# A change to a kernel

A Trainium2 kernel in Tile. Each change is traced through the code before it is run; then its result is given, and at the end why.

## The inputs

From the reference program:

~~~python
D_MODEL = 1024
BATCH = 1
SEQ = 512
DEPTH = 2
GRID_W = 64
CTX_LEN = 256
RET_HEADS = 4
RET_DK = 64
RET_DV = 128
RET_CHUNK = 128
RET_QK_W = RET_HEADS * RET_DK
RET_V_W = RET_HEADS * RET_DV
NA_HEADS = 8
NA_DH = 64
NA_KH = 8
NA_KW = 16
NA_W = NA_HEADS * NA_DH
MLA_HEADS = 8
MLA_Q_RANK = 256
MLA_KV_RANK = 256
MLA_NOPE = 64
MLA_ROPE = 32
MLA_DV = 64
MLA_V_W = MLA_HEADS * MLA_DV
D_FF = 4 * D_MODEL
ROPE_BASE = 10000.0
Q_BLOCK = 128
EPS = 1e-5
DEEPNORM_ALPHA = (2 * DEPTH) ** 0.25
DEEPNORM_BETA = (8 * DEPTH) ** -0.25
IN_SPLITS = (RET_QK_W, RET_QK_W, RET_V_W, RET_V_W, RET_V_W, NA_W, NA_W, NA_W,
             MLA_Q_RANK, MLA_KV_RANK, MLA_ROPE, D_MODEL, D_MODEL, D_MODEL)
IN_WIDTH = sum(IN_SPLITS)
kernel_name = 'hybrid_retention_natten_mla_dit_block'
_drawn_inputs = setup_inputs
def setup_inputs(seed: int = 0) -> dict:
    key = jax.random.key(seed)
    ks = jax.random.split(key, 24)
    f32 = jnp.float32
    L = DEPTH
    D = D_MODEL
    def nrm(k, shape, s):
        return s * jax.random.normal(k, shape, f32)
    base_decay = -(5.0 + jnp.arange(RET_HEADS, dtype=f32)) * float(np.log(2.0))
    return {
        'x': nrm(ks[0], (BATCH, SEQ, D), 1.0),
        'c': nrm(ks[1], (BATCH, D), 1.0),
        'ctx': nrm(ks[2], (BATCH, CTX_LEN, D), 1.0),
        'c_ctx': nrm(ks[3], (D,), 1.0),
        'w_ada': nrm(ks[4], (L, D, 6 * D), 0.5 * D ** -0.5),
        'b_ada': nrm(ks[5], (L, 6 * D), 0.01),
        'w_in': nrm(ks[6], (L, D, IN_WIDTH), D ** -0.5),
        'ret_log_decay': base_decay + nrm(ks[7], (L, 2, RET_HEADS), 0.1),
        'ret_gn_gain': 1.0 + nrm(ks[8], (L, RET_V_W), 0.02),
        'na_rpb': nrm(ks[9], (L, NA_HEADS, 2 * NA_KH - 1, 2 * NA_KW - 1), 0.1),
        'mla_q_norm': 1.0 + nrm(ks[10], (L, MLA_Q_RANK), 0.02),
        'mla_w_qup': nrm(ks[11], (L, MLA_Q_RANK, MLA_HEADS * (MLA_NOPE + MLA_ROPE)), MLA_Q_RANK ** -0.5),
        'mla_kv_norm': 1.0 + nrm(ks[12], (L, MLA_KV_RANK), 0.02),
        'mla_w_kvup': nrm(ks[13], (L, MLA_KV_RANK, MLA_HEADS * (MLA_NOPE + MLA_DV)), MLA_KV_RANK ** -0.5),
        'w_branch_ret': nrm(ks[14], (L, RET_V_W, D), DEEPNORM_BETA * RET_V_W ** -0.5),
        'w_branch_na': nrm(ks[15], (L, NA_W, D), DEEPNORM_BETA * NA_W ** -0.5),
        'w_branch_mla': nrm(ks[16], (L, MLA_V_W, D), DEEPNORM_BETA * MLA_V_W ** -0.5),
        'w_out': nrm(ks[17], (L, D, D), DEEPNORM_BETA * D ** -0.5),
        'w_ff1': nrm(ks[18], (L, D, D_FF), D ** -0.5),
        'w_ff2': nrm(ks[19], (L, D_FF, D), DEEPNORM_BETA * D_FF ** -0.5),
        'ln_gain': 1.0 + nrm(ks[20], (L, 2, D), 0.02),
        'ln_bias': nrm(ks[21], (L, 2, D), 0.01),
    }
def setup_inputs(seed=0):
    import zlib
    import numpy as np
    out = dict(_drawn_inputs(seed))
    spreads = {}
    factors = {'ctx': 5.032,
     'c_ctx': 4.182,
     'b_ada': 6.997,
     'ret_log_decay': 26.352,
     'ret_gn_gain': 8.0,
     'na_rpb': 64.0,
     'mla_q_norm': 8.0,
     'mla_w_qup': 8.0,
     'mla_kv_norm': 8.0,
     'mla_w_kvup': 5.608,
     'w_branch_na': 5.199,
     'w_branch_mla': 5.796,
     'ln_bias': 2.685}
    for name, (base, spread) in spreads.items():
        noise = np.random.default_rng([zlib.crc32(name.encode()), seed]).standard_normal(out[name].shape)
        drawn = base * np.exp(spread * noise) if base else spread * noise
        out[name] = jnp.asarray(drawn.astype(out[name].dtype))
    for name, factor in factors.items():
        out[name] = (out[name] * factor).astype(out[name].dtype)
    return out
~~~

## The kernel

This version passes the check below. Parts that the changes do not touch are left out, as marked.

~~~python
import math
from contextlib import ExitStack
import concourse.bass as bass
import concourse.tile as tile
from concourse import mybir
from concourse._compat import with_exitstack
F32 = mybir.dt.float32
F32R = mybir.dt.float32r
BF16 = mybir.dt.bfloat16
AF = mybir.ActivationFunctionType
ALU = mybir.AluOpType
AX = mybir.AxisListType.X
PSUM = bass.MemoryType.PSUM
DEPTH = 2
D = 1024
KT = D // 128
NX = 512
NZ = 256
GW = 64
EPS = 1e-5
ALPHA = (2 * DEPTH) ** 0.25
NEG = -1.0e30
MLA_SCALE = 96.0 ** -0.5
N_DBL = 30
N_SGL = 13
N_PT = 2
N_FT = 3
N_IDLE = 16
N_PIN = 38
OPEN_SPARE = True
OPEN_W = 1024
OPEN_ACT = True
N_W = 3
W_DVE = 512
PACE = (0.5, 0.67, 0.3, 0.4, 1.0)
WANT = ((4.0, 2.0, 4.0), (4.0, 2.0, 4.0))
class Units:
    def __init__(self):
        self.index = {}
        self.blocks = []
    def add(self, key, block):
        self.index[key] = len(self.blocks)
        self.blocks.append(block)
OFF = {}
# ... lines 45 to 70 left out
    def fm(w):
        k = w.shape[0] // 128
        return w.reshape(k, 128, w.shape[1]).transpose(1, 0, 2).reshape(128, -1)
# ... lines 74 to 76 left out
        def put(key, block):
            out[idx[(l,) + key], :, : block.shape[1]] = block
# ... lines 79 to 113 left out
SP_BADA, SP_GN, SP_QN, SP_KN, SP_LNG, SP_LNB, SP_LD = 0, 48, 52, 54, 56, 72, 88
SP_N = 96
# ... lines 116 to 118 left out
    def col(v):
        return v.reshape(-1, 128).T
# ... lines 121 to 129 left out
NA_START = (0, 8, 24, 32)
# ... lines 131 to 143 left out
TAB_N = 9
def tables():
    import numpy as np
    def ang(rot):
        t = np.arange(NX)
        n = rot // 4
        inv = (np.float32(10000.0) ** (-2.0 * np.arange(n, dtype=np.float32) / np.float32(rot // 2))).astype(np.float32)
        row, col = (t // GW).astype(np.float32), (t % GW).astype(np.float32)
        a = np.concatenate([row[:, None] * inv, col[:, None] * inv], axis=-1).astype(np.float32)
        return np.cos(a).T.astype(np.float32), np.sin(a).T.astype(np.float32)
# ... lines 154 to 173 left out
class Fill:
    def __init__(self):
        self.urgent = []
        self.jobs = []
        self.credit = 0.0
    def step(self):
        for queue in (self.urgent, self.jobs):
            while queue:
                c = next(queue[0], None)
                if c is not None:
                    return c
                queue.pop(0)
        return None
    def feed(self, want):
        self.credit += want
        while self.credit > 0:
            c = self.step()
            if c is None:
                self.credit = 0.0
                return
            self.credit -= c
    def finish(self, gen):
        if gen in self.urgent:
            self.urgent.remove(gen)
        for _ in gen:
            pass
    def rest(self):
        while self.step() is not None:
            pass
class Pending:
    def __init__(self):
        self.queue = []
    def add(self, gen):
        self.queue.append(gen)
    def step(self):
        while self.queue:
            if next(self.queue[0], "end") != "end":
                return
            self.queue.pop(0)
    def rest(self):
        while self.queue:
            self.step()
def cost(columns):
    return columns / 2400.0
@with_exitstack
def block_kernel(ctx, tc, xT, zT, cond, wu, sp, bias, tab, out):
    nc = tc.nc
    IDX = unit_index()
    const = ctx.enter_context(tc.tile_pool(name="const", bufs=1))
    dbls = ctx.enter_context(tc.tile_pool(name="dbls", bufs=N_DBL))
    sgls = ctx.enter_context(tc.tile_pool(name="sgls", bufs=N_SGL))
    pts_ = ctx.enter_context(tc.tile_pool(name="pts", bufs=N_PT))
    fts = ctx.enter_context(tc.tile_pool(name="fts", bufs=N_FT))
    wraw = ctx.enter_context(tc.tile_pool(name="wraw", bufs=3))
    graw = ctx.enter_context(tc.tile_pool(name="graw", bufs=1))
    wsp = ctx.enter_context(tc.tile_pool(name="wsp", bufs=N_W))
    small = ctx.enter_context(tc.tile_pool(name="small", bufs=4))
    dram = ctx.enter_context(tc.tile_pool(name="dram", bufs=1, space=bass.MemoryType.DRAM))
    ps_d = ctx.enter_context(tc.tile_pool(name="ps_d", bufs=3, space=PSUM))
    ps_s = ctx.enter_context(tc.tile_pool(name="ps_s", bufs=1, space=PSUM))
    ps_t = ctx.enter_context(tc.tile_pool(name="ps_t", bufs=1, space=PSUM))
    ps_o = ctx.enter_context(tc.tile_pool(name="ps_o", bufs=1, space=PSUM))
    count = [0]
    def nm(s):
        count[0] += 1
        return f"{s}_{count[0]}"
    def dbl(s="d"):
        return dbls.tile([128, 1024], F32, tag="dbl", name=nm(s))
    def sgl(s="s"):
        return sgls.tile([128, 512], F32, tag="sgl", name=nm(s))
    def ft(s="f"):
        return fts.tile([128, 512], F32, tag="ft", name=nm(s))
    def bank_d():
        return ps_d.tile([128, 512], F32, tag="pd", name=nm("pd"))
    def bank_s():
        return ps_s.tile([128, 1024], F32, tag="pss", name=nm("pss"))
    def bank_t():
        return ps_t.tile([128, 1024], F32, tag="pst", name=nm("pst"))
    def bank_o():
        return ps_o.tile([128, 512], F32, tag="pso", name=nm("pso"))
    class Turns:
        def __init__(self, alloc):
            self.alloc, self.left = alloc, []
        def __call__(self):
            if not self.left:
                t = self.alloc()
                self.left = [t[:, :512], t[:, 512:]]
            return self.left.pop(0)
    def tiny(n=4):
        return small.tile([128, 8], F32, tag="tiny", bufs=12, name=nm("tiny"))[:, :n]
    def R(ap):
        return ap.bitcast(F32R)
    act, dve, pool, pe, sync = nc.scalar, nc.vector, nc.gpsimd, nc.tensor, nc.sync
    fill, pend = Fill(), Pending()
    hooks = []
    def hi_of(dst, src, scale=1.0):
        act.activation(R(dst), src, AF.Copy, scale=scale)
    def lo_of(dst, src, hi, eng=None):
        (eng or dve).tensor_tensor(R(dst), src, hi, op=ALU.subtract)
    pins = [N_PIN]
    def fetch_in(dst, src):
        i = sync.dma_start(dst, src)
        if pins[0] > 0:
            pins[0] -= 1
            tc.keep_in_program_order(i)
    spt = []
    for l in range(DEPTH):
        t = const.tile([128, SP_N], F32, name=f"sp{l}")
        sync.dma_start(t, sp[l])
        spt.append(t)
    ctab = const.tile([128, 136], F32, name="ctab")
    sync.dma_start(ctab, tab[7, :, :136])
    ident = ctab[:, :128]
    half = const.tile([128, 4], F32, name="half")
    dve.memset(half, -0.5)
    ones = const.tile([128, 1], F32, name="ones")
    dve.memset(ones, 1.0 / D)
    def load(*key, spare=False):
        raw = dbl("wraw") if spare else wraw.tile([128, 1024], F32, tag="wraw", name=nm("wraw"))
        fetch_in(raw, wu[IDX[key]])
        return raw
    def weight(*key, own=False, spare=False, w_dve=W_DVE):
        raw = load(*key, spare=spare)
        if own:
            w = (dbl("w"), dbl("w"))
        else:
            t = wsp.tile([128, 2, 1024], F32, tag="wsp", name=nm("wsp"))
            w = (t[:, 0], t[:, 1])
        hi_of(w[0], raw)
        for eng, cols in ((dve, slice(0, w_dve)), (pool, slice(w_dve, 1024))):
            if cols.start < cols.stop:
                lo_of(w[1][:, cols], raw[:, cols], w[0][:, cols], eng)
        return w
    def weight_part(key, off, n):
        raw = sgl("wpr")[:, :n]
        fetch_in(raw, wu[IDX[key]][:, off : off + n])
        w = (dbl if n > 256 else sgl)("wp").rearrange("p (t n) -> p t n", t=2)
        w = (w[:, 0, :n], w[:, 1, :n])
        hi_of(w[0], raw)
        lo_of(w[1], raw, w[0])
        return w
    def mm3(ps, a, b, start, stop):
        pe.matmul(ps, R(a[0]), R(b[0]), start=start, stop=False)
        pe.matmul(ps, R(a[0]), R(b[1]), start=False, stop=False)
        pe.matmul(ps, R(a[1]), R(b[0]), start=False, stop=stop)
    def cut(pair, cols):
        return (pair[0][:, cols], pair[1][:, cols])
    def fm(ps, w, off, h, ks, nk):
        for k in ks:
            o = off + 128 * k
            mm3(ps, cut(w, slice(o, o + 128)), h[k], k == 0, k == nk - 1)
    def fm_groups(w, off, groups, nk):
        r = []
        for h, n in groups:
            p = bank_d()[:, :n]
            fm(p, w, off, h, range(nk), nk)
            r.append(p)
        return r
    mods = [const.tile([128, 48, 2], F32, name=f"mod{l}") for l in range(DEPTH)]
    MOD_ADJUST = ((0, 1), (1, 1), (0, 0.5 / ALPHA), (0, 1), (1, 1), (0, 1.0 / ALPHA))
    def conditioning():
        ts = [pts_.tile([128, 1536], F32, tag="pt", name=nm("cond")) for _ in range(2)]
        for i, t in enumerate(ts):
            c = t[:, :D]
            sync.dma_start(c, cond[i : i + 1, :].partition_broadcast(128))
            h = dbl("cth")
            act.activation(h, c, AF.Tanh, scale=0.5)
            dve.scalar_tensor_tensor(c, h, 1.0, c, ALU.add, ALU.mult)
        return [t[:, :D] for t in ts] + [ts[0][:, D:].bitcast(BF16)]
    def modulation(l, c, raw, cs, pinned=False, shared=()):
        for t in shared:
            h = dbl("prod")
# ... lines 346 to 356 left out
    class Paced:
        def __init__(self, gen):
            self.gen, self.credit = gen, 0.0
        def step(self, rate):
            self.credit += rate
            while self.credit >= 1.0:
                self.credit -= 1.0
                next(self.gen, None)
        def rest(self):
            for _ in self.gen:
                pass
    def modulations(units, cs):
        def fetch(u):
            t = graw.tile([128, 1024], F32, tag="graw", name=nm("graw"))
            sync.dma_start(t, wu[IDX[u[0], "ada", u[1]]])
            return t
        units = list(units)
        raw = fetch(units[0])
# ... lines 375 to 380 left out
    def mod(l, kind, f, tok):
        return mods[l][:, 8 * kind + f, tok : tok + 1]
    def halves(t, n):
        return [t[:, i * n : (i + 1) * n] for i in range(t.shape[-1] // n)]
    def new_operand(n, nk):
        if n == 512:
            return [tuple(halves(dbl("op"), 512)) for _ in range(nk)]
        if nk == 1:
            return [tuple(halves(sgl("op"), 256))]
        r = []
        for _ in range(nk // 2):
            a = halves(dbl("op"), 256)
            r += [(a[0], a[1]), (a[2], a[3])]
        return r
    def new_tiles(n, nk):
        r = []
        while len(r) < nk:
            r += halves(dbl("t"), n)
        return r[:nk]
    def split_into(pair, src, eng=None):
        hi_of(pair[0], src)
        lo_of(pair[1], src, pair[0], eng)
    def affine_split(pair, src, scale, shift, eng, by_act=False):
        t = sgl("mh")[:, : src.shape[-1]]
        if by_act:
            act.activation(t, src, AF.Identity, scale=scale, bias=shift)
        else:
            dve.tensor_scalar(t, src, scale, shift, op0=ALU.mult, op1=ALU.add)
        act.activation(R(pair[0]), src, AF.Identity, scale=scale, bias=shift)
        lo_of(pair[1], t, pair[0], eng)
    def transposed(src, nkt, ps):
        for k in range(nkt):
            pe.transpose(ps[:, 128 * k : 128 * k + 128], src[:, 128 * k : 128 * k + 128], ident)
        v = ps[:, : 128 * nkt].rearrange("p (k q) -> p k q", q=128)
        t = pts_.tile([128, 1536], F32, tag="pt", name=nm("pt"))[:, : 256 * nkt].rearrange("p (k q) -> p k q", q=256)
        for a in range(0, nkt, 4):
            n = min(4, nkt - a)
            hi_of(t[:, a : a + n, 0:128], v[:, a : a + n])
            lo_of(t[:, a : a + n, 128:256], v[:, a : a + n], t[:, a : a + n, 0:128])
        return [t[:, k] for k in range(nkt)]
    def soft(p, src, nmax, scale):
        s = tiny(2)
        act.activation(p, src, AF.Exp, bias=nmax, scale=scale, accum_out=s[:, 0:1])
        dve.reciprocal(s[:, 1:2], s[:, 0:1])
        dve.tensor_scalar(p, p, s[:, 1:2], 0.0, op0=ALU.mult, op1=ALU.add)
    def weighted(o, vts, pts):
        n = len(vts)
        for k in range(n):
            pe.matmul(o, R(vts[k]), R(pts[k]), start=k == 0, stop=k == n - 1)
    def gather_o(t, o, nblk):
        v = o[:, : 256 * nblk].rearrange("p (b q) -> p b q", q=256)
        tmp = sgl("go")[:, : 128 * nblk].rearrange("p (b q) -> p b q", q=128)
        act.activation(tmp, v[:, :, 128:256], AF.Copy)
        dve.tensor_tensor(t, v[:, :, 0:128], tmp, op=ALU.add)
    def fold(y, t, odd):
        a, b = (64, 0) if odd else (0, 64)
        n = t.shape[-1]
        s = sgl("fo")[:, :n]
        act.activation(s[a : a + 64], t[b : b + 64], AF.Copy)
        pool.tensor_tensor(y[a : a + 64], t[a : a + 64], s[a : a + 64], op=ALU.add)
    def v_tile(dst, ps, hd):
        n = ps.shape[-1] // hd
        v = ps.rearrange("p (h d) -> p h d", d=hd)
        d = dst[:, : 2 * hd * n].rearrange("p (h t d) -> p h t d", h=n, t=2)
        hi_of(d[:, :, 0], v)
        lo_of(d[:, :, 1], v, d[:, :, 0])
    def token_major(ps, lhs, ws, nk_unit, nk):
        for k in range(nk):
            w = ws[k // nk_unit]
            o = (k % nk_unit) * 256
            a = lhs(k)
            pe.matmul(ps, R(a[0]), R(w[0][:, o : o + 256]), start=k == 0, stop=False)
            pe.matmul(ps, R(a[1]), R(w[0][:, o : o + 256]), start=False, stop=False)
            pe.matmul(ps, R(a[0]), R(w[1][:, o : o + 256]), start=False, stop=k == nk - 1)
    def tok_tiles(h, n):
        def one(i):
            return lambda k: cut(h[k], slice(128 * i, 128 * i + 128))
        return [one(i) for i in range(n // 128)]
    def plain_item(get, pst, finish):
        st = {}
        def s0():
            scores, st["v"] = get()
            sps = st["s"]()
            for i in range(2):
                scores(sps[:, 256 * i : 256 * i + 256], i)
            m = tiny(2)
            dve.tensor_reduce(m, sps.rearrange("p (i n) -> p i n", i=2), AX, ALU.max, negate=True)
            p = st["p"] = sgl("p")
            for i in range(2):
                soft(p[:, 256 * i : 256 * i + 256], sps[:, 256 * i : 256 * i + 256], m[:, i : i + 1], 1.0)
        def s1():
            st["pt"] = transposed(st["p"], 4, pst())
        def s2():
            o = bank_o()
            for i in range(2):
                weighted(o[:, 256 * i : 256 * i + 256], st["v"], st["pt"][2 * i : 2 * i + 2])
            t = sgl("tz")[:, :256]
            gather_o(t.rearrange("p (b q) -> p b q", q=128), o, 2)
            finish(t)
        return st, (s0, s1, s2)
    def pipeline(items, lags, want):
        n = len(items)
        for t in range(n + lags[-1]):
            for s, lag in enumerate(lags):
                if 0 <= t - lag < n:
                    items[t - lag][s]()
                fill.feed(want / len(lags))
            for hook in hooks:
                hook()
    def token_sums(cols):
        ps = bank_o()
        for terms, c in cols:
            for i, t in enumerate(terms):
                pe.matmul(ps[:, c : c + 1], t, ones, start=i == 0, stop=i == len(terms) - 1)
        return ps
    def spread(ps, o, vec, n):
        for i in range(n // 128):
            pe.transpose(ps[:, o + 128 * i : o + 128 * i + 128], vec[:, i : i + 1].broadcast_to([128, 128]), ident)
    class Normed:
        def __init__(self, l, gain, n, banks):
            self.g = [spt[l][:, gain + i : gain + i + 1] for i in range(2)]
            self.n = n
            self.raw = [sgl("pr")[:, :n] for _ in range(2)]
            self.sq = [sgl("sq")[:, :n] for _ in range(2)]
            for i in range(2):
                act.activation(self.raw[i], banks[i], AF.Copy)
                act.activation(self.sq[i], banks[i], AF.Square)
        def sums(self):
            nt = self.n // 128
            ss = token_sums([([q[:, 128 * i : 128 * i + 128] for q in self.sq], i) for i in range(nt)])
            self.rs = tiny(nt)
            dve.tensor_scalar(self.rs, ss[:, :nt], D / 256.0, EPS, op0=ALU.mult, op1=ALU.add)
            pool.tensor_tensor(self.rs, self.rs, half[:, 0:1].broadcast_to([128, nt]), op=ALU.pow)
        def result(self):
            ps = bank_d()[:, : self.n]
            spread(ps, 0, self.rs, self.n)
            o = new_operand(self.n, 2)
            for i in range(2):
                dve.scalar_tensor_tensor(self.raw[i], self.raw[i], self.g[i], ps, ALU.mult, ALU.mult)
                split_into(o[i], self.raw[i])
            return o
    def mla(l, hx, hz, need, qn, kn, res, want, ahead):
# ... lines 523 to 525 left out
        ys = [[dram.tile([128, n], F32, name=f"my{l}_{i}_{n}") for i in range(4)] for n in ((NX, NZ) if need else (NX,))]
        res.extend(ys)
        krd = [dram.tile([32, 1024], F32, name=f"kr{l}_{i}") for i in range(2)]
        lhss = tok_tiles(kn[0], NX) + tok_tiles(kn[1], NZ)
        state = {}
        def prep_rope():
            krx, krz = new_operand(NX, 1)[0], new_operand(NZ, 1)[0]
            w = weight(l, "pkr", 0)
            ps, pz = fm_groups(w, 0, [(hx, NX), (hz, NZ)], KT)
            t = sgl("kr")
            dve.tensor_tensor(t[64:128], ps[64:128], ktab[64:128], op=ALU.mult)
            t2 = sgl("kr2")
            act.activation(t2[64:96], t[96:128], AF.Copy)
            pool.tensor_tensor(t[64:96], t[64:96], t2[64:96], op=ALU.add)
            hi_of(krx[0][64:96], t[64:96])
            lo_of(krx[1][64:96], t[64:96], krx[0][64:96])
            hi_of(krz[0][64:96], pz[64:96])
            lo_of(krz[1][64:96], pz[64:96], krz[0][64:96])
            for i in range(2):
                sync.dma_start(krd[0][:, 512 * i : 512 * i + 512], krx[i][64:96])
                for o in range(2):
                    sync.dma_start(krd[1][:, 512 * o + 256 * i : 512 * o + 256 * i + 256], krz[i][64:96])
        def prep_values(hg):
            vup = weight_part((l, "vup", hg), 0, 512)
            vs = new_tiles(512, 6)
            for i0 in range(0, 6, 2):
                ps = bank_d()
                for i in range(2):
                    p = ps[:, 256 * i : 256 * i + 256]
                    token_major(p, lhss[i0 + i], [vup], 2, 2)
                    v_tile(vs[i0 + i], p, 64)
            state["v", hg] = vs
        def prep_keys(pair):
            kup = weight_part((l, "kup", 0), 256 * pair, 256)
            ts = [dbl("k") for _ in range(3)]
            for t, d in zip(ts, (krd[0], krd[0], krd[1])):
                sync.dma_start(t[64:96], d)
            kx2 = [tuple(halves(t, 512)) for t in ts[:2]]
            a = halves(ts[2], 256)
            kz2 = [(a[0], a[1]), (a[2], a[3])]
            for src, dst2 in zip(fm_groups(kup, 0, [(kn[0], NX), (kn[1], NZ)], 2), (kx2, kz2)):
                hi_of(dst2[0][0][0:64], src[0:64])
                lo_of(dst2[0][1][0:64], src[0:64], dst2[0][0][0:64])
                t = sgl("kt")[:, : src.shape[-1]]
                act.activation(t[0:64], src[64:128], AF.Copy)
                hi_of(dst2[1][0][0:64], t[0:64])
                lo_of(dst2[1][1][0:64], t[0:64], dst2[1][0][0:64])
            state["k", pair] = (kx2, kz2)
            yield cost(6 * 768)
        def prep_query(head):
            qup = weight_part((l, "qup", head // 4), 256 * (head % 4), 256)
            pq = fm_groups(qup, 0, [(qn[0], NX)] + ([(qn[1], NZ)] if need else []), 2)
            qx, qz = new_operand(NX, 1)[0], None
            t = sgl("q")
            dve.tensor_tensor(t, pq[0], qtab, op=ALU.mult)
            t2 = sgl("q2")
            act.activation(t2[64:96], t[96:128], AF.Copy)
            pool.tensor_tensor(t[64:96], t[64:96], t2[64:96], op=ALU.add)
            hi_of(qx[0][0:96], t[0:96])
            lo_of(qx[1][0:96], t[0:96], qx[0][0:96])
            if need:
                qz = new_operand(NZ, 1)[0]
                t = sgl("qz")[:, :NZ]
                act.activation(t[0:96], pq[1][0:96], AF.Copy, scale=MLA_SCALE)
                hi_of(qz[0][0:96], t[0:96])
                lo_of(qz[1][0:96], t[0:96], qz[0][0:96])
            state["q", head] = (qx, qz)
            yield cost(6 * (768 if need else 512))
        def scores(ps, q, k, i):
            a = [x[0:96, 128 * i : 128 * i + 128] for x in q]
            mm3(ps, a, [x[0:96] for x in k], True, True)
        jobs = {}
        def begin(head):
            for g in jobs.pop(head):
                fill.finish(g)
        def queue_next(head):
            if head == 7:
                ahead()
                return
            jobs[head + 1] = ([prep_keys((head + 1) // 2)] if head % 2 else []) + [prep_query(head + 1)]
            fill.urgent.extend(jobs[head + 1])
        def done(head, g, t):
            odd = head % 2
            if not odd:
                state["y", g] = sgl("my")[:, : t.shape[-1]]
            y = state["y", g]
            fold(y, t, odd)
            if odd:
                sync.dma_start(ys[g][head // 2], y)
        def x_item(head, i):
            st = {}
            pair, odd = head // 2, head % 2
            def s0():
                if i == 0:
                    begin(head)
                qx = state["q", head][0]
                kx, kz = (state["k", pair][j][odd] for j in range(2))
                sps = bank_s()
                scores(sps[:, :512], qx, kx, i)
                scores(sps[:, 512:768], qx, kz, i)
                m = tiny(1)
                dve.tensor_reduce(m, sps[:, :768], AX, ALU.max, negate=True)
                p = st["p"] = dbl("p")[:, :768]
                soft(p, sps[:, :768], m, 1.0)
                if i == 0:
                    queue_next(head)
            def s1():
                st["pt"] = transposed(st["p"], 6, bank_t())
            def s2():
                if i == 0:
                    state["tx"] = sgl("tx")
                if i % 2 == 0:
                    state["o"] = bank_o()
                o, tx = state["o"], state["tx"]
                vh = [v[:, 128 * (head % 4) : 128 * (head % 4) + 128] for v in state["v", head // 4]]
                weighted(o[:, 256 * (i % 2) : 256 * (i % 2) + 256], vh, st["pt"])
                if i % 2:
                    gather_o(tx[:, 128 * i - 128 : 128 * i + 128].rearrange("p (b q) -> p b q", q=128), o, 2)
                if i == 3:
                    done(head, 0, tx)
            return s0, s1, s2
        def z_item(head):
            def get():
                qz = state["q", head][1]
                kz = state["k", head // 2][1][head % 2]
                vh = [v[:, 128 * (head % 4) : 128 * (head % 4) + 128] for v in state["v", head // 4]]
                return (lambda ps, i: scores(ps, qz, kz, i)), vh[4:6]
            st, stages = plain_item(get, bank_t, lambda t: done(head, 1, t))
            st["s"] = lambda: bank_s()[:, :512]
            return stages
        prep_rope()
        fill.feed(want)
        prep_values(0)
        fill.feed(want)
        jobs[0] = [prep_keys(0), prep_query(0)]
        begin_jobs = jobs[0]
        fill.finish(begin_jobs[0])
        fill.finish(begin_jobs[1])
        fill.feed(want)
        for hg in range(2):
            items = []
            for head in range(4 * hg, 4 * hg + 4):
                items += [x_item(head, i) for i in range(4)]
                if need:
                    items.append(z_item(head))
            pipeline(items, (0, 1, 2), want)
            if hg == 0:
                prep_values(1)
    class Natten:
        def __init__(self, l, hx, hz, need, res):
            self.l, self.hx, self.hz, self.need = l, hx, hz, need
            self.ys = [[dram.tile([128, n], F32, name=f"ny{l}_{i}_{n}") for i in range(4)]
                       for n in ((NX, NZ) if need else (NX,))]
            res.extend(self.ys)
            self.state = {}
            self.jobs = {}
            self.bank = Turns(bank_s)
            self.bank_t = Turns(bank_t)
            t = graw.tile([128, 1024], F32, tag="graw", name=nm("zbias"))
            self.zbias = halves(t, 512)
            for t in self.zbias:
                dve.memset(t[:, 256:512], 0.0)
        def values(self, hg):
            l = self.l
            lhss = tok_tiles(self.hx, NX) + tok_tiles(self.hz, NZ)
            wv = [weight(l, "nv", hg, j) for j in range(2)]
            vd = dram.tile([NX, 512], F32, name=f"vd{l}_{hg}")
            vz = new_tiles(512, 2)
            for i0 in range(0, 6, 2):
                ps = bank_d()
                for i in (i0, i0 + 1):
                    p = ps[:, 256 * (i - i0) : 256 * (i - i0) + 256]
                    token_major(p, lhss[i], wv, 4, KT)
                    d = sgl("nv") if i < 4 else vz[i - 4]
                    v_tile(d, p, 64)
                    if i < 4:
                        sync.dma_start(vd[128 * i : 128 * i + 128, :], d)
                yield cost(48 * 256)
            vcol = vd.rearrange("(r c) n -> c r n", c=GW)
            vx = new_tiles(512, 7)
            for i in range(7):
                sync.dma_start(vx[i], vcol[8 * i : 8 * i + 16])
            self.state["v", hg] = (vx, vz)
        def stacked(self, dst, src, scale, view, query):
            xs, low = dst
            for o, x in enumerate(xs):
                r, q = (slice(0, 64), slice(64, 128))[:: 1 - 2 * o]
                hi_of(view(x)[r], src[r], scale)
                lo = x[q] if query else low[r]
                dve.scalar_tensor_tensor(R(view(lo)), src[r], scale, view(x)[r], ALU.mult, ALU.subtract)
                if not query:
                    pool.tensor_copy(R(x[q]), x[r])
        def project(self, name, pair, scale, zneed):
            w = weight(self.l, name, pair)
            query = name == "nq"
            ps = fm_groups(w, 0, [(self.hx, NX)] + ([(self.hz, NZ)] if zneed else []), KT)
            x = halves(dbl("nop"), 512)
            xl = None if query else sgl("nlo")
            self.stacked((x, xl), ps[0].rearrange("p (r c) -> p c r", c=GW), scale, lambda t: t.rearrange("p (c r) -> p c r", c=GW), query)
            z = zl = None
            if zneed:
                z = halves(sgl("nop"), 256)
                zl = None if query else sgl("nlo")[:, :256]
                self.stacked((z, zl), ps[1], scale, lambda t: t, query)
            self.state[name, pair] = ((x, xl), (z, zl))
            yield cost(24 * (768 if zneed else 512))
        def scores(self, ps, q, qcols, k, kcols, o):
            rows = slice(64 * o, 64 * o + 64)
            pe.matmul(ps, R(q[0][o][:, qcols]), R(k[0][o][:, kcols]), start=True, stop=False)
            pe.matmul(ps, R(q[0][o][rows, qcols]), R(k[1][rows, kcols]), start=False, stop=True)
        def pair_jobs(self, pair):
            return [self.project("nk", pair, 1.0, True), self.project("nq", pair, 0.125, self.need)]
        def start(self):
            self.jobs[0] = [self.values(0)] + self.pair_jobs(0)
            fill.urgent.extend(self.jobs[0])
        def begin(self, pair):
            for g in self.jobs.pop(pair):
                fill.finish(g)
        def load_bias(self, n):
            if n < 32:
                head, b = divmod(n, 4)
                i = sync.dma_start(self.zbias[n % 2][:, :256], bias[self.l, head, b // 2, :, 256 * (b % 2) : 256 * (b % 2) + 256])
                if n < 2:
                    tc.keep_in_program_order(i)
        def queue_next(self, pair, ahead):
            if pair == 3:
                ahead()
                return
            self.jobs[pair + 1] = self.pair_jobs(pair + 1) + ([self.values(1)] if pair == 1 else [])
            fill.urgent.extend(self.jobs[pair + 1])
        def x_item(self, pair, o, b, ahead):
            st = {}
            state = self.state
            head = 2 * pair + o
            vc = slice(128 * (head % 4), 128 * (head % 4) + 128)
            keys = ((0, 2), (1, 3), (3, 5), (4, 6))[b]
            def s0():
                if o == 0 and b == 0:
                    self.begin(pair)
                n = 4 * head + b
                if n == 0:
                    self.load_bias(0)
                self.load_bias(n + 1)
                kx, kz = state["nk", pair]
                qx, _ = state["nq", pair]
                sps = self.bank()
                a = slice(128 * b, 128 * b + 128)
                k0 = 8 * NA_START[b]
                self.scores(sps[:, :256], qx, a, kx, slice(k0, k0 + 256), o)
                self.scores(sps[:, 256:], qx, a, kz, slice(0, 256), o)
                m = tiny(1)
                p = st["p"] = sgl("p")
                dve.tensor_tensor_reduce(p, sps, self.zbias[n % 2], -1.0, 3.0e38, ALU.add, ALU.min, m)
                soft(p, p, m, -1.0)
                if o == 0 and b == 0:
                    self.queue_next(pair, ahead)
            def s1():
                st["pt"] = transposed(st["p"], 4, self.bank_t())
            def s2():
                vx, vz = state["v", pair // 2]
                if b == 0:
                    state["tx"] = sgl("ntx")
                if b % 2 == 0:
                    state["o"] = bank_o()
                ops, tx = state["o"], state["tx"]
                j = b % 2
                vts = [vx[keys[0]][:, vc], vx[keys[1]][:, vc], vz[0][:, vc], vz[1][:, vc]]
                weighted(ops[:, 256 * j : 256 * j + 256], vts, st["pt"])
                if j:
                    gather_o(tx[:, 128 * b - 128 : 128 * b + 128].rearrange("p (b q) -> p b q", q=128), ops, 2)
                if b == 3:
                    if o == 0:
                        state["y"] = sgl("ny")
                    y = state["y"]
                    fold(y, tx, o)
                    if o:
                        yo = sgl("nyo")
                        pool.tensor_copy(yo.rearrange("p (r c) -> p c r", c=GW), y.rearrange("p (c r) -> p c r", c=GW))
                        sync.dma_start(self.ys[0][pair], yo)
            return s0, s1, s2
        def z_item(self, pair, o):
            state = self.state
            head = 2 * pair + o
            vc = slice(128 * (head % 4), 128 * (head % 4) + 128)
            def get():
                qz, kz, vz = state["nq", pair][1], state["nk", pair][1], state["v", pair // 2][1]
                def scores(ps, i):
                    self.scores(ps, qz, slice(128 * i, 128 * i + 128), kz, slice(0, 256), o)
                return scores, [vz[0][:, vc], vz[1][:, vc]]
            def finish(t):
                if o == 0:
                    state["yz"] = sgl("nyz")[:, :256]
                fold(state["yz"], t, o)
                if o:
                    sync.dma_start(self.ys[1][pair], state["yz"])
            st, stages = plain_item(get, self.bank_t, finish)
            st["s"] = self.bank
            return stages
        def run(self, want, ahead):
            items = []
            for head in range(8):
                items += [self.x_item(head // 2, head % 2, b, ahead) for b in range(4)]
                if self.need:
                    items.append(self.z_item(head // 2, head % 2))
            pipeline(items, (0, 2, 3), want)
    def ret_gates(l, hx, hz, need, store):
        tiles = (tok_tiles(hx, NX) + tok_tiles(hz, NZ))[: 6 if need else 4]
        for p2 in range(2):
            for i in range(len(tiles)):
                store[p2, i] = [dram.tile([128, 256], F32, name=f"gd{l}_{p2}_{i}_{dr}") for dr in range(2)]
        for p2 in range(2):
# ... lines 837 to 846 left out
    class Retention:
        def __init__(self, l, hx, hz, need, gates, res):
            self.l, self.hx, self.hz, self.need, self.gates = l, hx, hz, need, gates
            self.ys = [[dram.tile([128, n], F32, name=f"ry{l}_{i}_{n}") for i in range(4)]
                       for n in ((NX, NZ) if need else (NX,))]
            res.extend(self.ys)
            S = spt[l]
            e, u, d, r = tiny(8), tiny(8), tiny(8), tiny(8)
            lg = self.lg = const.tile([128, 8], F32, name=f"lg{l}")
            act.activation(e, S[:, SP_LD : SP_LD + 8], AF.Exp)
            dve.tensor_scalar(u, e, -1.0, 1.0, op0=ALU.mult, op1=ALU.add)
            dve.tensor_scalar(d, u, -1.0, 1.0, op0=ALU.mult, op1=ALU.add)
            act.activation(u, u, AF.Ln)
            dve.tensor_scalar(r, d, 1e-30, 0.0, op0=ALU.max, op1=ALU.add)
            dve.reciprocal(r, r)
            dve.tensor_tensor(r, r, e, op=ALU.mult)
            dve.tensor_tensor(u, u, r, op=ALU.mult)
            dve.tensor_scalar(d, d, 0.0, -1.0, op0=ALU.is_equal, op1=ALU.mult)
            dve.tensor_tensor(d, d, e, op=ALU.mult)
            dve.tensor_tensor(lg, u, d, op=ALU.add)
            kd = self.kd = const.tile([128, 2, 4, 2], F32, name=f"kd{l}")
            cd = self.cd = const.tile([128, 4], F32, name=f"cd{l}")
            for i in range(2):
                for dr in range(2):
                    dve.tensor_scalar(kd[:, i, :, dr], lg[:, 4 * dr : 4 * dr + 4], ctab[:, 130 + 2 * dr + i : 131 + 2 * dr + i], 0.0, op0=ALU.mult, op1=ALU.add)
            act.activation(kd, kd, AF.Exp)
            for dr in range(2):
                rows = slice(64 * dr, 64 * dr + 64)
                act.activation(cd[rows], lg[rows, 4 * dr : 4 * dr + 4], AF.Exp, scale=256.0)
            self.state = {}
            self.bank = Turns(bank_s)
        def prep(self, p2):
            l, need, lg = self.l, self.need, self.lg
            hx, hz = self.hx, self.hz
# ... lines 881 to 991 left out
        def item(self, p2, o, c):
# ... lines 993 to 996 left out
            def s0():
# ... lines 998 to 1009 left out
                for d, parts in ((0, ((0, 0, 256), (384, 0, 128))), (384, ((256, 256, 256), (0, 384, 128)))):
                    f = sgl("pf")[:, :384]
                    e = 0
                    for a, b, n in parts:
                        dve.tensor_tensor(f[:, e : e + n], sc[:, a : a + n], gm[o][:, b : b + n], op=ALU.mult)
                        e += n
                    split_into((t[:, d : d + 384], u[:, d : d + 384]), f, pool)
                st["p"] = [(t[:, :384], u[:, :384]), (t[:, 384:], u[:, 384:])]
            def s1():
                qx, qz, kx, kz, vs, gm, st1, st2, qc = self.state[p2]
                prob = st["p"]
                ops = bank_t().rearrange("p (t c h v) -> p t c h v", c=2, t=2, h=2)
                for ct in range(2):
                    for dr in range(2):
# ... lines 1024 to 1035 left out
                        for n, (a, b) in enumerate(mms):
                            pe.matmul(ops[:, dr, ct], R(a), R(b), start=n == 0, stop=n == len(mms) - 1)
                ov = st["ov"] = sgl("ro").rearrange("p (c t v) -> p c t v", c=2, t=2)
                for dr in range(2):
                    act.activation(ov[:, :, dr], ops[:, dr, :, 0], AF.Copy)
                    dve.tensor_tensor(ov[:, :, dr], ops[:, dr, :, 1], ov[:, :, dr], op=ALU.add)
                mv = small.tile([128, 4, 2], F32, tag="mv", name=nm("mv"))
                st6 = small.tile([128, 4, 6], F32, tag="st6", name=nm("st6"))
                rs = small.tile([128, 4], F32, tag="rs", name=nm("rs"))
# ... lines 1045 to 1054 left out
            def s2():
# ... lines 1056 to 1060 left out
                    self.state["y"] = [sgl("ry")[:, :n] for n in ((NX, NZ) if self.need else (NX,))]
                y = self.state["y"]
                dst = y[0][:, c0 : c0 + 256] if c < 2 else y[1]
                dve.tensor_scalar(dst, ps, spt[self.l][:, SP_GN + h : SP_GN + h + 1], 0.5, op0=ALU.mult, op1=ALU.mult)
                if c == (2 if self.need else 1):
                    for g in range(len(self.ys)):
                        sync.dma_start(self.ys[g][h], y[g])
            return s0, s1, s2
        def run(self, p2, want, later):
            hooks.append(lambda: later.step(PACE[0]))
            pipeline([self.item(p2, o, c) for o in range(2) for c in range(3 if self.need else 2)], (0, 2, 4), want)
            hooks.pop()
    def gate_tiles(l, groups, store):
        for b in range(3):
            for f in range(KT):
                store[b, f] = [dram.tile([128, n], F32, name=f"gg{l}_{b}_{f}_{n}") for _, n in groups]
        for b in (2, 1, 0):
            for f in range(KT):
                w = weight(l, f"g{b}", f)
                for g, (h, n) in enumerate(groups):
                    ps = bank_d()[:, :n]
                    fm(ps, w, 0, h, range(KT), KT)
                    t = ft("gate")[:, :n]
                    act.activation(t, ps, AF.Tanh, scale=0.5)
                    act.dma_start(store[b, f][g], t)
                    yield cost(24 * n)
    def branch_operands(sizes, y):
        ops = [new_operand(n, 4) for n in sizes]
        for g, n in enumerate(sizes):
            for k in range(4):
                t = sgl("yb")[:, :n]
                sync.dma_start(t, y[g][k])
                split_into(ops[g][k], t)
        return ops
    def branch(l, b, sizes, y, gates, total, final, later, ops=None):
        ops = ops or branch_operands(sizes, y)
        fresh = not total
        if fresh:
            total.extend(new_tiles(n, KT) for n in sizes)
        tiles = [(f, g, n) for f in range(KT) for g, n in enumerate(sizes)]
        def fetch(f, g, n):
            t = ft("gl")[:, :n]
            sync.dma_start(t, gates[b, f][g])
            return t
        ahead = fetch(*tiles[0])
        early = []
        for i, (f, g, n) in enumerate(tiles):
            if f % 2 == 0 and g == 0:
                w = weight(l, "br", b, f // 2)
                if final and f == 0:
                    bt = Turns(bank_t)
                    for ff, gg, nn in tiles[: 2 * len(sizes)]:
                        ps = (bank_d() if gg == 0 else bt())[:, :nn]
                        fm(ps, w, 512 * ff, ops[gg], range(3), 4)
                        early.append(ps)
            t = ahead
            if i + 1 < len(tiles):
                ahead = fetch(*tiles[i + 1])
            if early:
                ps = early.pop(0)
                fm(ps, w, 512 * (f % 2), ops[g], [3], 4)
            else:
# ... lines 1123 to 1127 left out
            else:
# ... lines 1129 to 1131 left out
                if final:
                    split_into(final[g][f], a, pool)
            if g == 0:
                later.step(PACE[1])
            yield cost(12 * n)
    class Stats:
        def __init__(self, n):
            self.n = n
            self.s, self.q = sgl("lns")[:, :n], sgl("lnq")[:, :n]
            self.first = None
        def add(self, f, u):
            if f == 0:
                act.activation(self.q, u, AF.Square)
                self.first = u
                return
            t = sgl("lnt")[:, : self.n]
            act.activation(t, u, AF.Square)
            dve.tensor_tensor(self.q, self.q, t, op=ALU.add)
            (pool if f % 2 else dve).tensor_tensor(self.s, self.first if f == 1 else self.s, u, op=ALU.add)
    def layer_norm(l, which, tok, us, st, dst, lm, kind, ready):
# ... lines 1152 to 1161 left out
        S = spt[l]
# ... lines 1163 to 1187 left out
    NAMES = (("pkv", 0), ("pkv", 1), ("pq", 0), ("pq", 1))
    def first_weights(l, which, **kw):
        return [weight(l, *NAMES[i], own=i >= 2, **kw) for i in which]
    def outer(banks, ws, h, k):
        for ps, w in zip(banks, ws):
            fm(ps, w, 0, h, [k], KT)
    def normed_all(specs, want):
        ns = [Normed(*s) for s in specs]
        for x in ns:
            x.sums()
        fill.feed(want)
        r = []
        for x in ns:
            r.append(x.result())
        return r
    xd = [dram.tile([128, NX], F32, name=f"xd{f}") for f in range(KT)]
# ... lines 1204 to 1207 left out
        for _ in range(N_IDLE):
# ... lines 1209 to 1215 left out
        def inputs(k):
            for kind in (1, 0):
                raw = dbl("ada")
                fetch_in(raw, wu[IDX[0, "ada", 8 * kind + k]])
                modulation(0, 8 * kind + k, raw, cs, shared=(1,) if kind == 0 else ())
            t, u = sgl("x0"), sgl("z0")[:, :NZ]
            fetch_in(t, xT[128 * k : 128 * k + 128, :])
            fetch_in(u, zT[128 * k : 128 * k + 128, :])
            return t, u
        tiles = inputs(0)
# ... lines 1226 to 1241 left out
        need = l < DEPTH - 1
        want = WANT[l]
# ... lines 1244 to 1272 left out
        later = Paced(iter(()))
# ... lines 1274 to 1296 left out
        for _ in branch(l, 0, sizes, y_ret, g_mix, total, yop, later, ops):
# ... lines 1298 to 1301 left out
        def nothing(f):
            pass
# ... lines 1304 to 1309 left out
            def finish(f, ps):
                dve.scalar_tensor_tensor(uu[f], ps, mod(l, 2, f, tok), uu[f], ALU.mult, ALU.add)
                st.add(f, uu[f])
# ... lines 1313 to 1390 left out
                        def ready(f, tok=tok, aa=aa):
                            if tok == 0:
                                sync.dma_start(xd[f], aa[f])
                    else:
                        def ready(f, cols=cols, aa=aa):
                            sync.dma_start(out[128 * f : 128 * f + 128, cols], aa[f])
# ... lines 1397 to 1421 left out
def kernel(**inputs):
# ... lines 1423 to 1436 left out
    aps = {k: nc.dram_tensor(k, v.shape, mybir.dt.from_np(v.dtype), kind="ExternalInput").ap() for k, v in arrays.items()}
    o = nc.dram_tensor("outT", (D, NX), F32, kind="ExternalOutput").ap()
# ... lines 1439 to 1443 left out
~~~

## The check

Each version is built for the chip and then run in the instruction-level simulator with its race detector on. The run must end, and the outputs must be finite and agree with the reference within bounds. A version can fail by a data race, a semaphore race, a deadlock, NaN or inf, wrong values, a read of memory that it has not written, or a refusal by the build. The simulator fills memory that was never written with NaN and refuses most reads of bytes that still belong to an earlier tile. Tile gives a tile its slot at its first write; tiles of one tag take their slots in the order in which the code first writes them, while other ready work may be reordered; a deadlock over slots is found when the kernel is built.

## Change 1, to the kernel above

~~~diff
--- before.py
+++ after.py
@@ -265,7 +265,6 @@
         return ap.bitcast(F32R)
     act, dve, pool, pe, sync = nc.scalar, nc.vector, nc.gpsimd, nc.tensor, nc.sync
     fill, pend = Fill(), Pending()
-    hooks = []
     def hi_of(dst, src, scale=1.0):
         act.activation(R(dst), src, AF.Copy, scale=scale)
     def lo_of(dst, src, hi, eng=None):
@@ -478,15 +477,15 @@
             gather_o(t.rearrange("p (b q) -> p b q", q=128), o, 2)
             finish(t)
         return st, (s0, s1, s2)
-    def pipeline(items, lags, want):
+    def pipeline(items, lags, want, tick=None):
         n = len(items)
         for t in range(n + lags[-1]):
             for s, lag in enumerate(lags):
                 if 0 <= t - lag < n:
                     items[t - lag][s]()
                 fill.feed(want / len(lags))
-            for hook in hooks:
-                hook()
+            if tick:
+                tick(t)
     def token_sums(cols):
         ps = bank_o()
         for terms, c in cols:
@@ -554,9 +553,20 @@
                     p = ps[:, 256 * i : 256 * i + 256]
                     token_major(p, lhss[i0 + i], [vup], 2, 2)
                     v_tile(vs[i0 + i], p, 64)
+                yield cost(12 * 256)
             state["v", hg] = vs
+        def fetch_pair(pair):
+            t = state["w", pair] = graw.tile([128, 1024], F32, tag="graw", name=nm("wpair"))
+            fetch_in(t[:, :512], wu[IDX[l, "qup", pair // 2]][:, 512 * (pair % 2) : 512 * (pair % 2) + 512])
+            fetch_in(t[:, 512:768], wu[IDX[l, "kup", 0]][:, 256 * pair : 256 * pair + 256])
+        def split_weight(raw):
+            w = sgl("wp")
+            w = (w[:, :256], w[:, 256:])
+            split_into(w, raw)
+            return w
         def prep_keys(pair):
-            kup = weight_part((l, "kup", 0), 256 * pair, 256)
+            kup = split_weight(state["w", pair][:, 512:768])
+            yield 0.0
             ts = [dbl("k") for _ in range(3)]
             for t, d in zip(ts, (krd[0], krd[0], krd[1])):
                 sync.dma_start(t[64:96], d)
@@ -573,7 +583,10 @@
             state["k", pair] = (kx2, kz2)
             yield cost(6 * 768)
         def prep_query(head):
-            qup = weight_part((l, "qup", head // 4), 256 * (head % 4), 256)
+            qup = split_weight(state["w", head // 2][:, 256 * (head % 2) : 256 * (head % 2) + 256])
+            if head % 2 and head < 7:
+                fetch_pair(head // 2 + 1)
+            yield 0.0
             pq = fm_groups(qup, 0, [(qn[0], NX)] + ([(qn[1], NZ)] if need else []), 2)
             qx, qz = new_operand(NX, 1)[0], None
             t = sgl("q")
@@ -602,8 +615,11 @@
             if head == 7:
                 ahead()
                 return
-            jobs[head + 1] = ([prep_keys((head + 1) // 2)] if head % 2 else []) + [prep_query(head + 1)]
-            fill.urgent.extend(jobs[head + 1])
+            new = ([prep_keys((head + 1) // 2)] if head % 2 else []) + [prep_query(head + 1)]
+            for g in new:
+                next(g)
+            jobs.setdefault(head + 1, []).extend(new)
+            fill.urgent.extend(new)
         def done(head, g, t):
             odd = head % 2
             if not odd:
@@ -653,24 +669,25 @@
             st, stages = plain_item(get, bank_t, lambda t: done(head, 1, t))
             st["s"] = lambda: bank_s()[:, :512]
             return stages
+        fetch_pair(0)
         prep_rope()
         fill.feed(want)
-        prep_values(0)
+        for _ in prep_values(0):
+            pass
         fill.feed(want)
         jobs[0] = [prep_keys(0), prep_query(0)]
         begin_jobs = jobs[0]
         fill.finish(begin_jobs[0])
         fill.finish(begin_jobs[1])
         fill.feed(want)
-        for hg in range(2):
-            items = []
-            for head in range(4 * hg, 4 * hg + 4):
-                items += [x_item(head, i) for i in range(4)]
-                if need:
-                    items.append(z_item(head))
-            pipeline(items, (0, 1, 2), want)
-            if hg == 0:
-                prep_values(1)
+        items = []
+        for head in range(8):
+            items += [x_item(head, i) for i in range(4)] + ([z_item(head)] if need else [])
+        def tick(t):
+            if t == len(items) // 2 + 1:
+                for _ in prep_values(1):
+                    pass
+        pipeline(items, (0, 1, 2), want, tick)
     class Natten:
         def __init__(self, l, hx, hz, need, res):
             self.l, self.hx, self.hz, self.need = l, hx, hz, need
@@ -681,10 +698,6 @@
             self.jobs = {}
             self.bank = Turns(bank_s)
             self.bank_t = Turns(bank_t)
-            t = graw.tile([128, 1024], F32, tag="graw", name=nm("zbias"))
-            self.zbias = halves(t, 512)
-            for t in self.zbias:
-                dve.memset(t[:, 256:512], 0.0)
         def values(self, hg):
             l = self.l
             lhss = tok_tiles(self.hx, NX) + tok_tiles(self.hz, NZ)
@@ -736,6 +749,10 @@
         def pair_jobs(self, pair):
             return [self.project("nk", pair, 1.0, True), self.project("nq", pair, 0.125, self.need)]
         def start(self):
+            t = graw.tile([128, 1024], F32, tag="graw", name=nm("zbias"))
+            self.zbias = halves(t, 512)
+            for t in self.zbias:
+                dve.memset(t[:, 256:512], 0.0)
             self.jobs[0] = [self.values(0)] + self.pair_jobs(0)
             fill.urgent.extend(self.jobs[0])
         def begin(self, pair):
@@ -1067,9 +1084,8 @@
                         sync.dma_start(self.ys[g][h], y[g])
             return s0, s1, s2
         def run(self, p2, want, later):
-            hooks.append(lambda: later.step(PACE[0]))
-            pipeline([self.item(p2, o, c) for o in range(2) for c in range(3 if self.need else 2)], (0, 2, 4), want)
-            hooks.pop()
+            items = [self.item(p2, o, c) for o in range(2) for c in range(3 if self.need else 2)]
+            pipeline(items, (0, 2, 4), want, lambda t: later.step(PACE[0]))
     def gate_tiles(l, groups, store):
         for b in range(3):
             for f in range(KT):
~~~

### Trace

1. The diff, hunk by hunk.
 - `hooks = []` is removed. `pipeline` gains `tick`, called once per trip with `t`.
 - `prep_values` yields inside its loop and becomes a generator. It still uses one dbl for `vup`, three dbl for `vs`, and `bank_d`.
 - `fetch_pair` is new: one "graw" tile (pool of one slot) with two DMAs into columns 0:512 and 512:768.
 - `split_weight` is new: one sgl split into 256 + 256.
 - `prep_keys` and `prep_query` read the graw tile, yield 0.0, then go on. An odd query head below 7 fetches the next pair.
 - `queue_next` runs the first step of each new job at once.
 - The two pipelines of mla become one of eight heads, with `prep_values(1)` in its tick.
 - Natten's `zbias` (graw) moves from `__init__` to `start`.
 - `Retention.run` passes its step as `tick`.

2. Do the new columns match the old ones? Old: unit `head // 4`, offset `256 * (head % 4)`. New: unit `pair // 2`, base `512 * (pair % 2)`, then `256 * (head % 2)`. Head 0 gives 0. Head 3 has pair 1: 512 + 256 = 768 = 256·3. Head 6 has pair 3, unit 1: 512 + 0 = 256·2. Head 7 gives 768. For keys, `256 * pair` of `kup` goes to columns 512:768, and `[:, 512:768]` is what `prep_keys` reads. Columns 768:1024 are neither written nor read. The values agree.

3. Is each `state["w", pair]` set before it is read, and read fully before the slot is replaced?
 - `fetch_pair(0)` comes first. `fill.finish` of `prep_keys(0)` reads 512:768, and of `prep_query(0)` reads 0:256; head 0 is even, so no fetch.
 - Item 0's s0 calls `begin(0)`, which pops two exhausted generators harmlessly. Then `queue_next(0)` advances `prep_query(1)`: it reads 256:512 of pair 0 and then calls `fetch_pair(1)`.
 - `queue_next(1)` advances `prep_keys(1)` (512:768 of pair 1) and `prep_query(2)` (0:256). `queue_next(2)` advances `prep_query(3)`, then `fetch_pair(2)`.
 - At the end, `queue_next(6)` advances `prep_query(7)`, which reads pair 3 and fetches nothing.
 
 In every pair the third and last reader precedes the next fetch in the code, so the single slot is released by reads that stand earlier than the new first write. Tile orders the DMA after those reads. No read of a displaced tile arises.

4. Can the one graw slot form a cycle with `zbias`? Before, `zbias` was first written at construction and lived through all of Natten. If construction precedes mla, as `ahead` suggests, leaving it there would put a live tile before `fetch_pair(0)`. Now the memsets are in `start`, which also makes `self.jobs[0]`, popped by `begin(0)` before `self.load_bias(0)`. If `ahead` is Natten's `start`, it runs from `queue_next(7)`, after pair 3's last read in `queue_next(6)`. The caller is in lines left out. `modulations` also uses graw; its printed drivers are `later.step` in `Retention.run` and `branch`, and where it starts and ends is left out. On the printed lines no graw tile is held across a later graw first write that its own release needs.

5. Does the single pipeline read `state["v", 1]` too early? With `need`, there are 40 items and the tick fires at t = 21. In that trip s0 takes item 21, s1 item 20, s2 item 19, the z item of head 3 and last reader of `state["v", 0]`. The tick then builds `state["v", 1]`. At t = 22, s2 reaches item 20, head 4, and reads `state["v", 1]`. The z item's `get` reads values in s0, but head 4's z item is item 24, at t = 24. Without `need`: 32 items, tick at t = 17, s2 just did item 15; item 16 comes at t = 18. The boundary is exact in both layers.

6. Does `prep_values(1)` in mid-flight overfill the 30 dbl slots? Held: hx 8, hz 4, qn and kn 3 + 3 = 18. Added at t = 21: keys of pair 2, 3; queries of heads 4 and 5, 2; p of item 21, 1; `vup` 1; `vs` 3. That is 28, since the old values and pair 1's keys have had their last reads. p of item 21 is freed by transposes that need PSUM and "pt" only, with no later dbl. No cycle. PSUM: `prep_values` uses `bank_d`, and the items use pss, pst and pso.

7. Do the early splits overfill sgl (13)? Up to two "wp" tiles now stay from `queue_next` until the job runs. With them: `my` for x and z 2, `tx` 1, `qz` of two heads 2, `qtab` 1, giving 8; a z item's p makes 9. The remaining four serve short-lived tiles such as `kt`, `q`, `q2`, `go` and `fo`. The old path also took a raw sgl beside each split, and that one is gone. The holders wait on `fm_groups`, whose inputs `qn`/`kn` already exist. This one is tighter in time than before, yet not circular.

8. Generator mechanics: `next(g)` consumes the 0.0 yield, and `fill.urgent` then resumes at the ropes or matmuls. `begin(head)` finishes leftovers, so `state["q", head]` and `state["k", pair]` exist before s0 reads them. `setdefault(...).extend` finds no older list. `prep_values(0)` is drained by its `for`, so `state["v", 0]` is assigned after its last yield.

9. Are the operands legal? `split_into` writes `R(dst)` from ScalarE and VectorE, and `fm` cuts up to column 256 of a 256-wide half. All operands are SBUF at partition 0; the Trainium skill's hang with two SBUF inputs in different quadrants needs differing start quadrants, which these do not have.

10. Pins: `fetch_in` spends two pins on `fetch_pair(0)` if any are left by then, and in that case two later fetches lose theirs. If pins are left, they are pinned in program order, where graw's predecessors precede them. Removing `hooks` leaves no printed user; hidden lines that might use it cannot be judged. `later.step(PACE[0])` still runs once per trip, as the hook did.

11. Weighing: no fault was met. The riskiest new access is `fetch_pair` writing the one graw slot while query weights are still wanted; Tile orders the DMA after their reads, and `qup = split_weight(...)` stands before `fetch_pair(head // 2 + 1)`. What remains is a slot cycle over graw or sgl through unseen lines. The forecast is that the check is passed.

Verdict before the run: it passes the check (chance of passing: 83 in 100).

### Result

The version passed the check.

## Why change 1 passed

A near version deadlocked:

~~~text
DeadlockException: Deadlock detected!
Tile wpair_140_839 (needed by I-840, InstDMACopy from kernel.py::275) is waiting for a slot of tag 'graw' of pool 'graw' (bufs=1); all of that tag's slots are held by zbias_133_789.
Tile wsp_184_1163 (needed by I-1164, InstActivation from kernel.py::270) is waiting for a slot of tag 'wsp' of pool 'wsp' (bufs=3); all of that tag's slots are held by wsp_121_690, wsp_123_696, wsp_182_1157.
Tile wraw_306_1914 (needed by I-1915, InstDMACopy from kernel.py::275) is waiting for a slot of tag 'wraw' of pool 'wraw' (bufs=3); all of that tag's slots are held by wraw_183_1161, wraw_236_1501, wraw_238_1507.
[cut]
~~~

From that version to this one (the hunks that bear on the fault; 6 others are left out):

~~~diff
--- before.py
+++ after.py
@@ -705,8 +699,4 @@
             self.bank = Turns(bank_s)
             self.bank_t = Turns(bank_t)
-            t = graw.tile([128, 1024], F32, tag="graw", name=nm("zbias"))
-            self.zbias = halves(t, 512)
-            for t in self.zbias:
-                dve.memset(t[:, 256:512], 0.0)
         def values(self, hg):
             l = self.l
@@ -760,4 +750,8 @@
             return [self.project("nk", pair, 1.0, True), self.project("nq", pair, 0.125, self.need)]
         def start(self):
+            t = graw.tile([128, 1024], F32, tag="graw", name=nm("zbias"))
+            self.zbias = halves(t, 512)
+            for t in self.zbias:
+                dve.memset(t[:, 256:512], 0.0)
             self.jobs[0] = [self.values(0)] + self.pair_jobs(0)
             fill.urgent.extend(self.jobs[0])
~~~

The weak point is the single "graw" slot (`bufs=1`). Change 1 puts the mla pair weights there through `fetch_pair`, and Natten's `zbias` uses it too. A tile takes the slot at its first write. `zbias` is first written by `dve.memset(t[:, 256:512], 0.0)` and stays live until the last bias read of Natten's heads.

In the near version those lines stand in Natten's `__init__`. Its message says `wpair_140_839` waits for a "graw" slot held by `zbias_133_789`, so Natten was constructed before that pair fetch. The bias reads come in Natten's pipeline, likely behind mla's in the order of shared tags, so neither side can advance. The "wsp" and "wraw" waits in the message are likely consequences.

This version moves the tile to `start`. `jobs[0]` is made there, so it precedes `self.load_bias(0)`. If `start` is what `ahead` runs, which is on left-out lines, it follows the last pair read, made in `queue_next(6)`.

The kernel before the change kept the memset in `__init__` safely because mla then used `weight_part`, which takes "sgl" and "dbl" tiles and no "graw".

The rule, one slot granted in the order of first writes, comes from the stated rules of the check, and the message confirms the clash.

On a chip. No chip run of this version is shown, and a pass in the simulator leaves that open.

The trace in hindsight. Step 4 decided the case: it named `zbias` as a live tile ahead of `fetch_pair(0)` and `start` as what removes it, which the near version's message bears out. Recounted: step 3's three readers per pair; step 5's trips 21 and 17; step 6's 18 + 3 + 2 + 1 + 1 + 3 = 28 dbl; step 7's 9 of 13 sgl. Step 4 rested on left-out lines for what `ahead` is, for Natten's construction and for when `modulations` runs. Step 10's "two later fetches lose theirs" is unsupported. The old `weight_part` also called `fetch_in`, once each for the first `kup` and `qup`, so the two fetches of `fetch_pair(0)` replace calls that checked the same count and mainly come earlier. Whether any other fetch loses a pin depends on how many of the 38 are left by then, and the opening that spends them is left out. The pass settles the doubts over "graw" and "sgl" cycles in the build.

To carry over. When a change gives a one-slot tag a new user, find the first write and last read of each existing tile of that tag, and check that a long-lived one either has its last read before the new user's first write or is first written only after the new user's last read.
